# A change to a kernel

A Trainium2 kernel in raw Bass. Each change is traced through the code before it is run; then its result is given, and at the end why.

## The inputs

From the reference program:

~~~python
D_MODEL = 1024
BATCH = 1
SEQ = 256
DEPTH = 2
CHUNK = 64
GDN_HEADS = 8
GDN_DK = 128
GDN_DV = 128
GDN_CONV = 4
GDN_QK = GDN_HEADS * GDN_DK
GDN_V = GDN_HEADS * GDN_DV
GDN_IN = 2 * GDN_QK + 2 * GDN_V + 2 * GDN_HEADS
GDN_DT_MIN = 1e-3
GDN_DT_MAX = 1e-1
S5_GROUP = 16
S5_GROUPS = D_MODEL // S5_GROUP
S5_STATE = 64
S5_DT_MIN = 1e-3
S5_DT_MAX = 1e-1
D_FF = 11 * D_MODEL // 4
N_EXPERTS = 8
TOP_K = 2
D_FF_EXPERT = D_FF // 2
N_EVEN = (DEPTH + 1) // 2
N_ODD = DEPTH // 2
ALPHA = (2 * DEPTH) ** 0.25
BETA_INIT = (8 * DEPTH) ** -0.25
LN_EPS = 1e-5
NORM_EPS = 1e-6
DEPTH_2 = 1
PLE_DIM = 256
CONV_WIDTH = D_MODEL // 2
CONV_HEADS = 8
CONV_K = 3
SGU_WIDTH = D_MODEL // 2
SGU_HEADS = 8
SGU_HEAD_DIM = SGU_WIDTH // SGU_HEADS
CHUNK_2 = 128
MIX_WIDTH = CONV_WIDTH + SGU_WIDTH
IN_PROJ_WIDTH = 3 * CONV_WIDTH + 2 * SGU_WIDTH
N_GROUPS = 4
EXPERTS_PER_GROUP = 8
TOP_K_INNER = 2
D_EXPERT = D_MODEL // 2
EPS = 1e-6
_drawn_inputs = setup_inputs
def setup_inputs(seed=0):
    out = dict(first_inputs(seed))
    for name, value in second_inputs(seed + 1).items():
        if name != "x":
            out[name + "_2"] = value
    return out
def setup_inputs(seed=0):
    import zlib
    import numpy as np
    out = dict(_drawn_inputs(seed))
    spreads = {}
    factors = {'gdn_norm_g': 2.873,
     's5_lam_re': 8.0,
     's5_b_re': 3.083,
     's5_c_re': 3.142,
     'moe_b_router': 8.0,
     'g_sgu_2': 3.185,
     'b_group_2': 6.615,
     'b_router_2': 3.582,
     'g_ple_2': 7.891}
    for name, (base, spread) in spreads.items():
        noise = np.random.default_rng([zlib.crc32(name.encode()), seed]).standard_normal(out[name].shape)
        drawn = base * np.exp(spread * noise) if base else spread * noise
        out[name] = jnp.asarray(drawn.astype(out[name].dtype))
    for name, factor in factors.items():
        out[name] = (out[name] * factor).astype(out[name].dtype)
    return out
~~~

## The kernel

This version passes the check below. Parts that the changes do not touch are left out, as marked.

~~~python
from contextlib import ExitStack
from typing import NamedTuple
import numpy as np
import concourse.bass as bass
from concourse import mybir
F32 = mybir.dt.float32
F32R = mybir.dt.float32r
I32 = mybir.dt.int32
U32 = mybir.dt.uint32
ALU = mybir.AluOpType
ACT = mybir.ActivationFunctionType
AX = mybir.AxisListType
P = 128
SEQ, D = 256, 1024
HALVES, DC = SEQ // P, D // P
# ... lines 16 to 22 stand in the diff
STEP = 2
NSTEP = SEQ // STEP
FF_E = 1408
FF_BLOCKS = (4, 4, 3)
EXPERTS, SLOTS1 = 8, 128
GROUPS2, PER_GROUP = 4, 8
EXPERTS2 = GROUPS2 * PER_GROUP
PACK, SLOTS2, FF2 = 2, 64, 512
PACKS = EXPERTS2 // PACK
CONV2_TAPS, CW, SGU_HEADS = 3, 512, 8
ALPHA = 4.0 ** 0.25
LN_EPS, NORM_EPS = 1e-5, 1e-6
UNIT = 4096
RING = 3
# ... lines 37 to 45 left out
        self.sem, self.n = sem, 0
# ... lines 47 to 50 left out
def program(nc, I, out, upto="all"):
    ctx = ExitStack()
    with ctx:
# ... lines 54 to 56 left out
        def sem(name):
            if name not in sems:
                sems[name] = ctx.enter_context(nc.semaphore(name))
            return sems[name]
        xres = sb("xres", [P, HALVES, D])
        consts = sb("consts", [P, 18, P])
# ... lines 63 to 69 left out
        bank = [psum[:, i, :] for i in range(8)]
# ... lines 71 to 86 left out
        stats = cs(HALVES, 2, 6)
        mv = cs(HALVES, 2)
        rstd = cs(HALVES, 1)
# ... lines 90 to 100 left out
        g_cols = cs(3, DC)
# ... lines 102 to 107 left out
        w_r2, b_r2 = cr(DC, GROUPS2 + EXPERTS2), cr(GROUPS2 + EXPERTS2)
# ... lines 109 to 111 left out
        with nc.sbuf_tensor("sb_ring", [P, RING, UNIT], F32) as ring, \
                nc.sbuf_tensor("sb_xT", [P, DC, SEQ], F32) as xT, \
                nc.sbuf_tensor("sb_lnp", [P, 2, D], F32) as lnp, \
                nc.sbuf_tensor("sb_work", [P, WORK], F32) as work:
            pass
        ring_r = sb("ring_r", [P, RING, UNIT], F32R)
        xT_r = sb("xT_r", [P, DC, SEQ], F32R)
        lnp_r = sb("lnp_r", [P, 2, D], F32R)
        with nc.sbuf_tensor("sb_below_k0", [P, K0_AT], F32), \
                nc.sbuf_tensor("sb_k0_r", [P, D], F32R) as k0_r, \
                nc.sbuf_tensor("sb_below_ffn", [P, FFN_R_AT - K0_AT - D], F32), \
                nc.sbuf_tensor("sb_ffn_r", [P, 3 * D + 2 * SEQ], F32R) as ffn_r:
            pass
        with nc.sbuf_tensor("sb_below_gx", [P, GX_AT], F32), \
                nc.sbuf_tensor("sb_gx_r", [P, 4 * D], F32R) as gx_r, \
                nc.sbuf_tensor("sb_below_gw", [P, GW_AT - GX_AT - 4 * D], F32), \
                nc.sbuf_tensor("sb_gw_r", [P, 3, D], F32R) as gw_r:
# ... lines 129 to 134 left out
        S5_TMP, X2_AT, EXTRA_AT = 21664, 3 * D, 17920
# ... lines 136 to 139 left out
        x2_low = rounded("x2_low", X2_AT, DC, SEQ)
        y2_low = rounded("y2_low", X2_AT + DC * SEQ, DC, SEQ)
        ple_high = rounded("ple_high", EXTRA_AT, 3, D)
        ple_low = rounded("ple_low", 0, DC, SEQ)
        y2_high = rounded("y2_high", X2_AT + 2 * DC * SEQ, DC, SEQ)
# ... lines 145 to 151 stand in the diff
        out_even = rounded("out_even", XN_AT, 2, D)
        selT_packs = rounded("selT_packs", SEL_AT + 2 * HALVES * P + SEQ + 512, 2, SEQ)
# ... lines 154 to 156 left out
        with nc.sbuf_tensor("sb_spare", [P, UNIT], F32) as spare:
            pass
        s5_in_high = sb("s5_in_high", [P, 4, D], F32R)
        def bc(ap, axis, n):
            a = ap.unsqueeze(axis)
            shape = list(a.shape)
            shape[axis] = n
            return a.to_broadcast(shape)
# ... lines 165 to 170 left out
        x6_high, x6_low = x1_high, lnp_r
# ... lines 172 to 174 left out
        dve_link = Chain(sem("dve_link"))
        NLOADS = 10
        def phase(n):
            return 4 * (1 + BARRIERS.index(n))
        def phase_end(eng, n):
            eng.drain().then_inc(sem("phase_done"), 1)
            eng.wait_ge(sem("phase_done"), phase(n))
        def mm(o, lhsT, rhs, start=True, stop=True, **kw):
            return nc.tensor.matmul(o, lhsT, rhs, start=start, stop=stop, **kw)
        TSTAGE = {0: 0, 1: 1, 2: 2, 4: 3, 5: 4, 6: 5}
        D_S5IN, D_GLU, D_WIN2, D_WOUT2, D_PLE, D_END = 0, 8, 24, 44, 52, 60
        WOUT2_ORDER = ((0, 0), (0, 1), (1, 0), (1, 1), (0, 2), (0, 3), (1, 2), (1, 3))
# ... lines 187 to 199 left out
        def dn_piece(tile, p):
            u, i = dn_place(p)
            w = tile[:, u % RING, :].rearrange("p (k n) -> p k n", k=DC)
            return w[:, :, i * P:(i + 1) * P] if dn_columns(p) else w[:, 2 * i:2 * i + 2, :]
        def dn_buffer(p):
            t = s5_in_high if p < D_GLU else glu_high if p < D_WIN2 else mix_high if p < D_PLE else ple_high
            return t[:, p % 3, :].rearrange("p (k n) -> p k n", k=DC if dn_columns(p) else 2)
# ... lines 207 to 209 left out
                act.wait_ge(sem("dense_used"), p - 2)
# ... lines 211 to 214 left out
             .then_inc(sem("dense_low"), 1)
        def dn_columns_tensor(pe, p, o, xh, xlo):
            pe.wait_ge(sem("dense_low"), p + 1)
            wh_, wl_ = dn_buffer(p), dn_piece(ring_r, p)
# ... lines 219 to 222 left out
            ins.then_inc(sem("dense_used"), 1)
        def dn_rows_tensor(pe, p, o, xh, xlo):
            pe.wait_ge(sem("dense_low"), p + 1)
            i = dn_place(p)[1]
            wh_, wl_ = dn_buffer(p), dn_piece(ring_r, p)
            for h in range(HALVES):
                t = slice(h * P, (h + 1) * P)
                for k in range(2):
                    kk = 2 * i + k
                    mm(o[h], xh[:, kk, t], wh_[:, k, :], kk == 0, False)
                    mm(o[h], xlo[:, kk, t], wh_[:, k, :], False, False)
                    ins = mm(o[h], xh[:, kk, t], wl_[:, k, :], False, kk == DC - 1)
            ins.then_inc(sem("dense_used"), 1)
        def norm_stats(v, n, y, h, j, ins):
            dve_link(v, ins)
            ins = v.bn_stats(stats[:, h, j, :], y[:, h, 512 * j:512 * j + 512])
            if j == 1:
                row_moments(v, n, h, ins)
# ... lines 241 to 244 left out
        def row_moments(v, n, h, ins):
            dve_link(v, ins)
            dve_link(v, v.bn_aggr(mv[:, h, :], stats[:, h, :, :].rearrange("p a b -> p (a b)")))
            if n >= 4:
                dve_link(v, v.scalar_tensor_tensor(mv[:, h, 1:2], mv[:, h, 0:1], mv[:, h, 0:1], mv[:, h, 1:2], ALU.mult, ALU.add))
            dve_link(v, v.tensor_scalar(rtmp[:, h, :], mv[:, h, 1:2], LN_EPS if n < 4 else NORM_EPS, None, ALU.add))
            v.reciprocal(rtmp[:, h, :], rtmp[:, h, :]).then_inc(sem("var_inv"), 1)
        def rows_at(n):
            return 4 * ROWS_WRITTEN.index(n)
# ... lines 254 to 261 left out
                v.wait_ge(sem("rstd_ready"), 2 * n + h + 1)
                for f in quarters:
                    v.scalar_tensor_tensor(xn[:, h, f], xn[:, h, f], rstd[:, h, :], lnp[:, 1, f], ALU.mult, ALU.add)\
                     .then_inc(sem("rows_normed"), 1)
                return
            v.wait_ge(sem("rstd_ready"), 2 * n + h + 1)
            if n < 7:
                v.tensor_scalar(xn[:, h, :], y[:, h, :], rstd[:, h, :], None, ALU.mult).then_inc(sem("rows_normed"), 2)
            else:
                v.scalar_tensor_tensor(xn[:, h, :], y[:, h, :], rstd[:, h, :], lnp[:, 0, :], ALU.mult, ALU.mult)\
                 .then_inc(sem("rows_normed"), 2)
        def norm_vector(v, n, y, xn):
            for h in range(HALVES):
                norm_half(v, n, y, xn, h)
            v.wait_ge(sem("rows_normed"), rows_at(n) + 4)
        def norm_scalar(act, n):
            for h in range(HALVES):
                norm_root(act, n, h)
        def norm_root(act, n, h):
            act.wait_ge(sem("var_inv"), 2 * n + h + 1)
            act.activation(rstd[:, h, :], rtmp[:, h, :], ACT.Sqrt).then_inc(sem("rstd_ready"), 1)
        def turn_bank(n, h, q):
            return bank[2 * h + q if n == 0 else 4 + 2 * h + q]
        def turn_half(pe, n, xn, h):
            for q in range(2):
                rows = max(m for m in ROWS_WRITTEN if m <= n)
                pe.wait_ge(sem("rows_normed"), rows_at(rows) + 2 * h + (q + 1 if rows < 4 else 2))
                for c in range(4):
                    ins = pe.transpose(turn_bank(n, h, q)[:, c * P:(c + 1) * P],
                                       xn[:, h, (4 * q + c) * P:(4 * q + c + 1) * P], ident)
                ins.then_inc(sem("turned"), 1)
# ... lines 293 to 297 left out
            pe.wait_ge(sem("xT_ready"), 4 * (t + 1))
            if n in (0, 1):
                pe.wait_ge(sem("xl_ready"), 4 * (n + 1))
        def turn_evacuate(eng, n, gain, dst=None):
            for h in range(HALVES):
                turn_half_evacuate(eng, n, gain, dst, h)
# ... lines 304 to 306 left out
                eng.wait_ge(sem("turned"), 4 * t + 2 * h + q + 1)
# ... lines 308 to 313 left out
                ins.then_inc(sem("xT_ready"), 1)
# ... lines 315 to 325 left out
        S = cw(HEADS, P)
# ... lines 327 to 337 left out
        def bank3(b):
            return bank[b][:, :].rearrange("p (i c) -> p i c", i=HD)
# ... lines 340 to 394 left out
        def gdn_tensor(pe):
            for c in range(QKV):
# ... lines 397 to 399 left out
                wh_, wl_, o = gd_buffer(c), gd_piece(ring_r, c), bank[c % 4][:, 0:SEQ]
# ... lines 401 to 409 left out
            for j in range(2):
                if j == 1:
                    pe.wait_ge(sem("gates_vector"), 2)
                for i in range(4):
                    s = QKV + 4 * j + i
                    gd_split(pe, s)
                    wh_, wl_ = gd_buffer(s), gd_piece(ring_r, s)
                    for h in range(HALVES):
                        o, t = bank[4 + 2 * j + h][:, :], slice(h * P, (h + 1) * P)
                        for k in range(2):
                            kk = 2 * i + k
# ... lines 421 to 450 left out
            for G in range(NGRP):
# ... lines 452 to 468 left out
                for i in range(HD):
                    for c, r in enumerate(CH):
                        kk = kT[:, h0 + i, h * P + CHUNK * c:h * P + CHUNK * (c + 1)]
# ... lines 472 to 834 left out
                    v.wait_ge(sem("xT_ready"), 2 * h + q + 1)
# ... lines 836 to 913 left out
        def ffn_tensor(pe):
# ... lines 915 to 938 left out
            for h in range(HALVES):
                t = slice(h * P, (h + 1) * P)
                for s in range(FF_LAST, FF_PIECES):
# ... lines 942 to 945 left out
                    wh_, wl_, hh, hl = ff_buffer(s), ff_piece(ring_r, s), ff_hh[:, f % 3, :], ff_hl[:, f % 3, :]
# ... lines 947 to 998 left out
        def ffn_vector(v):
# ... lines 1000 to 1017 left out
            for h in range(HALVES):
                v.wait_ge(sem("ffn_used"), FF_LAST + h + 1)
                for j in range(2):
                    xs = xres[:, h, 512 * j:512 * j + 512]
# ... lines 1022 to 1027 left out
                    v.wait_ge(sem("xT_ready"), 4 + 2 * h + q + 1)
# ... lines 1029 to 1242 left out
                act.wait_ge(sem("dense_used"), D_S5IN + c + 1)
# ... lines 1244 to 1258 left out
                    act.wait_ge(sem("dense_used"), D_GLU + 8 * j + 8)
# ... lines 1260 to 1268 left out
        def s5_vector(v):
# ... lines 1270 to 1280 left out
            def summed(z):
                B = rotb[z % 2]
                v.wait_ge(sem("s5_pre"), z + 1)
                v.tensor_tensor(B[:, 0], B[:, 0], B[:, 1], ALU.add)
                v.tensor_tensor(B[:, 2], B[:, 2], B[:, 3], ALU.subtract).then_inc(sem("s5_turned"), 1)
# ... lines 1286 to 1334 left out
            for j in range(2):
                for h in range(HALVES):
# ... lines 1337 to 1339 left out
                    xs = xres[:, h, 512 * j:512 * j + 512]
# ... lines 1341 to 1355 left out
        ew = Carver(work, 0, WORK)
        xeT = ew(DC, P)
        assert ew.at == SEL_AT
        sel = ew(HALVES, P)
        selg = ew(HALVES, P)
        selT = ew(SEQ)
        e_silu = [ew(512) for _ in range(2)]
        e_hid = ew(512)
        assert ew.at == TURNED_AT
# ... lines 1365 to 1373 stand in the diff
        topi = ew(HALVES, 8)
        oh = ew(2, HALVES, 8)
        gw = ew(HALVES, 8)
        ohG = ew(HALVES, 4)
        gexp = ew(HALVES, 4)
        mask1, comb1 = ew(HALVES, EXPERTS), ew(HALVES, EXPERTS)
# ... lines 1380 to 1393 left out
        def logits_tensor(pe, n):
            t, m = TSTAGE[n], 0 if n == 2 else 1
            w, ne = (w_r1, w_r2)[m], (EXPERTS, GROUPS2 + EXPERTS2)[m]
            pe.wait_ge(sem("router_loaded"), 64)
            for h in range(HALVES):
                pe.wait_ge(sem("xT_ready"), 4 * t + 2 * h + 2)
                for k in range(DC):
                    ins = mm(bank[h][0:ne, 0:P], w[:, k, :], xT[:, k, h * P:(h + 1) * P], k == 0, k == DC - 1)
                ins.then_inc(sem("logits_ps"), 1)
            for h in range(HALVES):
                pe.wait_ge(sem("logitsT_done"), 2 * m + h + 1)
                ins = pe.transpose(bank[2][:, ne * h:ne * (h + 1)], lgT[0:ne, h * P:(h + 1) * P], ident[0:ne, 0:ne])
            ins.then_inc(sem("logits_ps"), 1)
        def logits_scalar(act, n):
            m = 0 if n == 2 else 1
            ne = (EXPERTS, GROUPS2 + EXPERTS2)[m]
            for h in range(HALVES):
                act.wait_ge(sem("logits_ps"), 3 * m + h + 1)
                act.activation(lgT[0:ne, h * P:(h + 1) * P], bank[h][0:ne, 0:P], ACT.Copy).then_inc(sem("logitsT_done"), 1)
# ... lines 1413 to 1438 left out
        moe_end = ew.at
# ... lines 1440 to 1512 left out
        def moe1_tensor(pe):
# ... lines 1514 to 1538 left out
            def up(e, name, o):
                n = FF_BLOCKS[int(name[1])] * P
                slots = slice(P * (e % 2), P * (e % 2) + P)
                for ab in range(2):
                    i = 2 * M1_STREAM.index(name) + ab
                    pe.wait_ge(sem("m1_split"), NH * e + i + 1)
                    for k in range(DC // 2):
                        kk = DC // 2 * ab + k
# ... lines 1547 to 1574 left out
            pe.wait_ge(sem("rows_split"), 1)
# ... lines 1576 to 1633 left out
        def moe1_scalar(act):
# ... lines 1635 to 1642 left out
            def outputs(e):
                if e < EXPERTS:
                    act.wait_ge(ped, M1_PE[e - 1, "d2b"])
                for i in range(2):
                    if e == EXPERTS:
                        act.wait_ge(ped, M1_PE[LAST_EXPERT, ("d2a", "d2b")[i]])
                    act.activation(OUT_HIGH[(e - 1) % 2][:, 512 * i:512 * i + 512], bank[4 + i][:, :], ACT.Copy,
                                   scale=gate_slot[:, (e - 1) % 2:(e - 1) % 2 + 1]).then_inc(step, 1)
# ... lines 1651 to 1658 left out
            def turned(e, b):
                act.wait_ge(ped, M1_PE[e, f"t{b}"])
                act.activation(hth[:, b % 2, 0:FF_BLOCKS[b], :], bank3(6 if b == 0 else 7)[:, 0:FF_BLOCKS[b], :], ACT.Copy)\
                   .then_inc(step, 1)
            act.activation(x1_high[:, :, :], xres[:, :, :], ACT.Copy).then_inc(sem("rows_high"), 1)
# ... lines 1664 to 1711 left out
        def moe1_vector(v):
# ... lines 1713 to 1715 left out
            v.wait_ge(sem("logits_ps"), 3)
# ... lines 1717 to 1721 left out
            v.wait_ge(sem("rows_high"), 1)
            v.tensor_tensor(x1_low, xres[:, :, :], x1_high[:, :, :].bitcast(F32), ALU.subtract).then_inc(sem("rows_split"), 1)
# ... lines 1724 to 1743 left out
            def combined(e, *parts):
                for i in parts:
                    v.wait_ge(ped, M1_PE[e, f"c{i}"])
                    xs = xres[:, i // 2, 512 * (i % 2):512 * (i % 2) + 512]
# ... lines 1748 to 1758 left out
            def turned(e, b):
                n = FF_BLOCKS[b]
                v.wait_ge(actd, M1_ACT[e, f"th{b}"])
                v.tensor_tensor(htl[:, b % 2, 0:n, :], bank3(6 if b == 0 else 7)[:, 0:n, :],
                                hth[:, b % 2, 0:n, :].bitcast(F32), ALU.subtract).then_inc(step, 1)
# ... lines 1764 to 1828 left out
        M2_RING = {6: U_MOE2 - 3, 7: U_MOE2 - 2, 8: U_MOE2 - 1}
# ... lines 1830 to 1870 left out
        def packs_bank(i, first):
            return bank[(6, 7, 3, 2 if first else 6)[i]]
# ... lines 1873 to 1878 stand in the diff
                for c in range(2):
                    d = slice((2 * i + c) * P, (2 * i + c + 1) * P)
                    for h in range(HALVES):
                        mm(o[:, 2 * P * c:2 * P * (c + 1)], x6_high[:, h, d], sel_pair[:, h, :], h == 0, False)
                        ins = mm(o[:, 2 * P * c:2 * P * (c + 1)], x6_low[:, h, d], sel_pair[:, h, :], False, h == HALVES - 1)
# ... lines 1884 to 1904 left out
            def down_last():
                units = [unit(LAST_PACK, UP_UNITS + j).rearrange("p (e c n) -> p e c n", e=PACK, c=DOWN_C) for j in range(DOWN_UNITS)]
                for n in range(2):
                    for c in range(4):
                        for e in range(PACK):
                            r = slice(SLOTS2 * e, SLOTS2 * (e + 1))
                            ins = mm(bank[4 + n][r, :], e_hidT[:, c, r], units[c // DOWN_C][:, e, c % DOWN_C, 512 * n:512 * n + 512],
                                     c == 0, c == 3)
# ... lines 1913 to 1925 stand in the diff
                up(g, 1)
                if g > 0:
# ... lines 1928 to 1965 left out
                for c in range(4):
                    w = unit(g, UP_UNITS + c // DOWN_C).rearrange("p (e c n) -> p e c n", e=PACK, c=DOWN_C)
                    for n in range(2):
                        for e in range(PACK):
                            r = slice(SLOTS2 * e, SLOTS2 * (e + 1))
                            ins = mm(bank[4 + n][r, :], e_hidT[:, c, r], w[:, e, c % DOWN_C, 512 * n:512 * n + 512], c == 0, c == 3)
                    ins.then_inc(step, 1)
            flag = over_flag(pe, 1)
# ... lines 1974 to 1983 stand in the diff
                act.wait_ge(ped, M2_PE[g, f"x{i}"])
                for c in range(2):
                    q = 2 * i + c
                    ins = act.activation(xe_packs[q // 4][:, q % 4, :], packs_bank(i, g < 0)[:, 2 * P * c:2 * P * (c + 1)], ACT.Copy,
                                         scale=g_cols[:, 1, q:q + 1])
                ins.then_inc(step, 1)
            def outputs(g):
# ... lines 1991 to 1993 left out
                for i in range(2):
                    if g == PACKS:
# ... lines 1996 to 2002 stand in the diff
                if g > 0:
                    outputs(g)
# ... lines 2005 to 2008 left out
                if even:
                    act.wait_ge(ped, M2_PE[g, "st"])
                    act.activation(selT_packs[:, :, :], bank[3][:, :].rearrange("p (o t) -> p o t", o=2), ACT.Copy).then_inc(step, 1)
                    act.wait_ge(ped, M2_PE[g, "gs"])
                    act.activation(gate_slot, bank[6][:, 0:2], ACT.Copy).then_inc(step, 1)
                if more:
                    for i in range(4):
# ... lines 2016 to 2026 stand in the diff
            dve_link(v, v.tensor_tensor(ohG[:, :, :], bc(iota[:, 0:GROUPS2], 1, HALVES),
                                        topi[:, :, 0:1].to_broadcast([P, HALVES, GROUPS2]), ALU.is_equal))
            in_group = ohG[:, :, :].unsqueeze(3).to_broadcast(by_group)
            own_logits = comb2[:, :, :].rearrange("p h (g e) -> p h g e", g=GROUPS2)
            dve_link(v, v.tensor_tensor(own_logits, lg[:, :, GROUPS2:GROUPS2 + EXPERTS2].rearrange("p h (g e) -> p h g e", g=GROUPS2),
                                        in_group, ALU.mult))
            dve_link(v, v.tensor_reduce(lgE[:, :, :], comb2[:, :, :].rearrange("p h (g e) -> p h e g", g=GROUPS2), AX.X, ALU.add))
            pick_vector(v, lgE)
# ... lines 2035 to 2042 stand in the diff
                ins = v.tensor_scalar(rank2[:, 0:PACKS, h, :], mask2[:, h, :].rearrange("p (g e) -> p g e", e=PACK), 1.0, None, ALU.subtract)
            dve_link(v, ins)
# ... lines 2045 to 2057 left out
            def combined(g):
                for i in range(4) if g < PACKS else (0, 2, 1, 3):
                    v.wait_ge(ped, M2_PE[g, f"c{i}"])
                    xs = xres[:, i // 2, 512 * (i % 2):512 * (i % 2) + 512]
                    v.tensor_tensor(xs, xs, combine_bank(i), ALU.add).then_inc(step, 1)
# ... lines 2063 to 2194 left out
        def overflow_vector(v, n, flag=None):
# ... lines 2196 to 2198 left out
            with v.If((over_flag(v, n) if flag is None else flag) == 1):
                v.tensor_scalar(iota_over, iota, float(OVER_FIRST[n] + 1), None, ALU.add).then_inc(step, 1)
                with v.Fori(0, OVER_EXPERTS[n]) as it:
# ... lines 2202 to 2208 left out
                    for b, nch in enumerate(OVER_BLOCKS[n]):
# ... lines 2210 to 2213 left out
                        v.tensor_copy(e_hidT[:, 0:nch, :], bank3(2)[:, 0:nch, :]).then_inc(step, 1)
# ... lines 2215 to 2223 left out
        NC2 = CW // P
# ... lines 2225 to 2232 left out
        r_cols, r_cols2 = mw(SEQ), mw(SEQ)
        vst = mw(HALVES, 6)
# ... lines 2235 to 2244 stand in the diff
        assert mw.at <= EXTRA_AT, mw.at
        ple_g = ug.rearrange("p a b -> p (a b)")[:, 0:512]
        ple_t = vg.rearrange("p a b -> p (a b)")[:, 0:512]
        def x2_round(act, n):
            t = TSTAGE[n]
            for h in range(HALVES):
                for q in range(2):
                    o = (slice(None), slice(4 * q, 4 * q + 4), slice(h * P, (h + 1) * P))
                    act.wait_ge(sem("xT_ready"), 4 * t + 2 * h + q + 1)
                    act.activation(xT_r[o], x2_whole[o], ACT.Copy).then_inc(sem("x_rounded"), 1)
        def x2_split(v, n, *halves):
            m = 0 if n == 4 else 1
            for h in halves or range(HALVES):
                for q in range(2):
                    o = (slice(None), slice(4 * q, 4 * q + 4), slice(h * P, (h + 1) * P))
                    v.wait_ge(sem("x_rounded"), 10 * m + 2 * h + q + 1)
                    v.tensor_tensor(x2_low[o], x2_whole[o], xT_r[o].bitcast(F32), ALU.subtract).then_inc(sem("x_split"), 1)
        def mix2_tensor(pe):
            pe.wait_ge(sem("x_split"), 4)
            for j in range(3):
# ... lines 2265 to 2267 left out
                if j == 0:
# ... lines 2269 to 2271 left out
                    ins.then_inc(sem("side_ps"), 1)
            for j in range(2):
                if j == 1:
                    pe.wait_ge(sem("c_done"), NC2)
                o = tuple(bank[6 + h if j == 0 else h][:, :] for h in range(HALVES))
                if j == 0:
                    pe.wait_ge(sem("side_kept"), 2)
                for i in range(4):
                    dn_rows_tensor(pe, D_WIN2 + 12 + 4 * j + i, o, xT_r, x2_low)
            def mixed():
                pe.wait_ge(sem("z2_done"), NC2)
# ... lines 2283 to 2295 left out
            pe.wait_ge(sem("x_split"), 4 + NC2)
            for p, (j, i) in enumerate(WOUT2_ORDER):
                if p == 2:
                    mixed()
                    pe.wait_ge(sem("gelu2_done"), HALVES)
                if p == 3:
# ... lines 2302 to 2316 stand in the diff
        def mix2_scalar(act):
            mix2_loads(act)
            for c in range(NC2):
                dn_high(act, D_WIN2 + 3 + c)
                if c == 0:
                    norm_scalar(act, 4)
                act.wait_ge(sem("dense_used"), D_WIN2 + 2 * (c // 2) + 2)
                act.activation(cT[:, c, :], bank[c // 2][:, SEQ * (c % 2):SEQ * (c % 2) + SEQ], ACT.Copy).then_inc(sem("c_done"), 1)
            for p in range(D_WIN2 + 7, D_WIN2 + 17):
                dn_high(act, p)
            for c in range(NC2):
                act.wait_ge(sem("conv2_done"), c + 1)
                act.activation(y2_high[:, c, :], ycT[:, c, :], ACT.Copy).then_inc(sem("x_rounded"), 1)
            dn_high(act, D_WIN2 + 17)
            dn_high(act, D_WIN2 + 18)
            for j in range(2):
                for h in range(HALVES):
                    act.wait_ge(sem("dense_used"), D_WIN2 + 16 + 4 * j)
                    act.activation((ug, vg)[j][:, h, :], bank[6 + h if j == 0 else h][:, :], ACT.Gelu_apprx_tanh,
                                   scale=rstd[:, h, :]).then_inc(sem("gelu2_done"), 1)
# ... lines 2337 to 2342 left out
            for p in range(D_WOUT2 + 2, D_WOUT2 + 6):
                dn_high(act, p)
            for h in range(HALVES):
                act.wait_ge(sem("ys_ps"), h + 1)
# ... lines 2347 to 2357 stand in the diff
            dn_low(v, D_WIN2 + 3)
            for h in range(HALVES):
                v.wait_ge(sem("rstd_ready"), 2 * 4 + h + 1)
                v.tensor_scalar(r_diag[:, h, :], ident, rstd[:, h, :], None, ALU.mult).then_inc(sem("mix2_operand"), 1)
            v.memset(zT[:, :, 0:CONV2_TAPS - 1], 0.0)
            v.wait_ge(sem("mix2_loaded"), 32)
            v.tensor_tensor(wsT[:, :, :], wsT[:, :, :], bc(upto_t, 1, SGU_HEADS), ALU.mult).then_inc(sem("mix2_operand"), 1)
            for p in range(D_WIN2 + 4, D_WIN2 + 8):
                dn_low(v, p)
            v.wait_ge(sem("side_ps"), 1)
            v.tensor_copy(r_cols, bank[6][:, 0:SEQ]).then_inc(sem("side_kept"), 1)
            v.wait_ge(sem("side_kept"), 1)
            v.tensor_tensor(r_cols2, r_cols, bank[6][:, 0:SEQ], ALU.mult).then_inc(sem("side_kept"), 1)
            for c in range(NC2):
                dn_low(v, D_WIN2 + 8 + c)
                v.wait_ge(sem("c_done"), c + 1)
                v.wait_ge(sem("side_kept"), 2)
                dve_link(v, v.tensor_tensor(cT[:, c, :], cT[:, c, :], r_cols2, ALU.mult))
                v.wait_ge(sem("dense_used"), D_WIN2 + NC2 + 2 * (c // 2) + 2)
                v.tensor_tensor(zT[:, c, CONV2_TAPS - 1:], cT[:, c, :], bank[2 + c // 2][:, SEQ * (c % 2):SEQ * (c % 2) + SEQ],
                                ALU.mult).then_inc(sem("z2_done"), 1)
            v.wait_ge(sem("z2_done"), NC2)
            for c in range(NC2):
# ... lines 2381 to 2386 left out
                v.wait_ge(sem("dense_used"), D_WIN2 + 2 * NC2 + 2 * (c // 2) + 2)
# ... lines 2388 to 2390 left out
            for c in range(NC2):
                v.wait_ge(sem("x_rounded"), 4 + c + 1)
                v.tensor_tensor(y2_low[:, c, :], ycT[:, c, :], y2_high[:, c, :].bitcast(F32), ALU.subtract).then_inc(sem("x_split"), 1)
# ... lines 2394 to 2411 left out
            for p in range(D_WOUT2 + 3, D_WOUT2 + 6):
                dn_low(v, p)
            for h in range(HALVES):
                v.wait_ge(sem("x_rounded"), 8 + h + 1)
                v.tensor_tensor(y2_low[:, NC2:, h * P:(h + 1) * P], bank3(h), y2_high[:, NC2:, h * P:(h + 1) * P].bitcast(F32),
# ... lines 2417 to 2441 stand in the diff
        def sums_tensor(pe):
            for i in QUARTERS:
                pe.wait_ge(sem("m2_dve"), M2_DVE[PACKS, f"c{i}"])
                for c in range(4):
                    ins = pe.transpose(combine_bank(i)[:, c * P:(c + 1) * P],
                                       xres[:, i // 2, 512 * (i % 2) + c * P:512 * (i % 2) + (c + 1) * P], ident)
                ins.then_inc(sem("turned"), 1)
        def sums_evacuate(v):
            for m, i in enumerate(QUARTERS):
                v.wait_ge(sem("turned"), 4 * TSTAGE[6] + m + 1)
                v.tensor_tensor(quarter(ple_whole, i), combine_bank(i).rearrange("p (c t) -> p c t", c=4),
                                bc(g_cols[:, 2, 4 * (i % 2):4 * (i % 2) + 4], 2, P), ALU.mult).then_inc(sem("xT_ready"), 1)
        def sums_round(act):
            for m, i in enumerate(QUARTERS):
                act.wait_ge(sem("xT_ready"), 4 * TSTAGE[6] + m + 1)
                act.activation(quarter(xT_r, i), quarter(ple_whole, i), ACT.Copy).then_inc(sem("x_rounded"), 1)
        def sums_split(v):
            for m, i in enumerate(QUARTERS):
                v.wait_ge(sem("x_rounded"), 10 + m + 1)
                v.tensor_tensor(quarter(ple_low, i), quarter(ple_whole, i), quarter(xT_r, i).bitcast(F32), ALU.subtract)\
                 .then_inc(sem("x_split"), 1)
        def ple_tensor(pe):
            pe.wait_ge(sem("x_split"), 14)
# ... lines 2465 to 2467 left out
        def ple_scalar(act):
# ... lines 2469 to 2473 left out
            for i in range(4):
                act.wait_ge(sem("dense_used"), D_PLE + 4 + 4 * (i // 2))
                if i >= 1:
                    act.wait_ge(sem("ple_done"), i)
                act.activation(ple_g, bank[4 + i][:, :], ACT.Sigmoid, scale=rstd[:, i % 2, :]).then_inc(sem("ple_sig"), 1)
            norm_scalar(act, 7)
        def ple_vector(v):
            v.wait_ge(sem("dense_low"), D_PLE + 2)
# ... lines 2482 to 2486 left out
            v.wait_ge(sem("side_kept"), 2 + 4)
            for i in range(4):
# ... lines 2489 to 2493 left out
                xs = xres[:, h, 512 * j:512 * j + 512]
# ... lines 2495 to 2497 left out
        LAST = {"gdn": 1, "ffn": 2, "s5": 3, "moe1": 4, "mix2": 5, "moe2": 6, "all": 7}[upto]
# ... lines 2499 to 2501 left out
        def _(sp):
# ... lines 2503 to 2507 left out
            def released(u):
                if u < 0:
                    return
                if u < U_Z:
                    sp.wait_ge(sem("qkv_ps"), 4 * (u + 1))
                elif u < U_WOUT:
                    sp.wait_ge(sem("z_ps"), 2 * (u - U_Z + 1))
                elif u < U_FFN:
                    sp.wait_ge(sem("wout_ps"), 3 + u - U_WOUT)
                elif u < U_S5IN:
                    last = max(s for s in range(FF_PIECES) if ff_unit(s) == u)
                    sp.wait_ge(sem("ffn_used"), last + 1 if last < FF_LAST else FF_PIECES)
                elif u < U_GLU:
                    sp.wait_ge(sem("dense_used"), D_S5IN + 4 * (u - U_S5IN + 1))
                elif u < U_MOE1:
                    sp.wait_ge(sem("dense_used"), D_GLU + 4 * (u - U_GLU + 1))
                elif u < U_WIN2:
                    sp.wait_ge(sem("m1_split"), 2 * (u - U_MOE1 + 1))
                elif u < U_WOUT2:
                    sp.wait_ge(sem("dense_used"), D_WIN2 + 4 * (u - U_WIN2 + 1))
                elif u < U_MOE2:
                    sp.wait_ge(sem("dense_used"), D_WOUT2 + 6 + 2 * (u - U_WOUT2))
# ... lines 2530 to 2550 left out
            if LAST >= 2:
                for u in range(U_FFN, U_S5IN):
                    e, i = divmod(u - U_FFN, 9)
                    if u == U_FFN + RING:
                        sp.wait_ge(sem("phase_done"), phase(1))
# ... lines 2556 to 2583 left out
            def pack_load(n):
                g, j = divmod(n, UNITS_PACK)
                src = I["moe2_up"][g, j] if j < UP_UNITS else I["moe2_down"][g, j - UP_UNITS]
                sp.dma_start(home2(n), src).then_inc(sem(f"m2_loaded{n % HOMES2}"), 16)
            if LAST >= 5:
                dense_phase(U_WIN2, 5)
                dense_phase(U_WOUT2, 2)
                sp.wait_ge(sem("phase_done"), phase(4))
# ... lines 2592 to 2605 stand in the diff
                    pack_load(n)
                overflow_sync(sp, 1)
            if LAST >= 7:
                for u in (U_PLE + 1, U_PLE + 2):
                    home = [i for i in M2_RING if M2_RING[i] % RING == u % RING][0]
# ... lines 2611 to 2614 left out
            for h in range(HALVES):
                sp.wait_ge(sem("rows_normed"), rows_at(nst) + 2 * h + 2)
# ... lines 2617 to 2619 left out
        def _(pe):
# ... lines 2621 to 2626 left out
            if LAST >= 3:
# ... lines 2628 to 2630 left out
                phase_end(pe, 3)
            if LAST >= 4:
                moe1_tensor(pe)
                overflow_tensor(pe, 0)
                turn_tensor(pe, 4, xres)
# ... lines 2636 to 2642 stand in the diff
            if LAST >= 7:
                ple_tensor(pe)
        @block.scalar
        def _(act):
# ... lines 2647 to 2653 left out
            if LAST >= 4:
# ... lines 2655 to 2657 left out
                    dn_high(act, p)
                norm_scalar(act, 3)
                x2_round(act, 4)
# ... lines 2661 to 2667 stand in the diff
                for p in range(D_PLE, D_PLE + 2):
                    dn_high(act, p)
                sums_round(act)
                dn_high(act, D_PLE + 2)
            if LAST >= 7:
                ple_scalar(act)
        @block.vector
        def _(v):
# ... lines 2676 to 2682 left out
            if LAST >= 4:
                flag = moe1_vector(v)
                overflow_vector(v, 0, flag)
                for h in range(HALVES):
                    row_sums(v, 3, xres, h)
                for h in range(HALVES):
                    norm_half(v, 3, xres, xres, h)
                turn_evacuate(v, 4, g_cols[:, 0, :], x2_whole)
                x2_split(v, 4, 1)
# ... lines 2692 to 2698 stand in the diff
                sums_split(v)
            if LAST >= 7:
                ple_vector(v)
        @block.gpsimd
        def _(g):
            gdn_gpsimd(g)
            phase_end(g, 1)
            if LAST >= 3:
                phase_end(g, 3)
            if LAST >= 4:
                for p in range(D_WIN2, D_WIN2 + 3):
# ... lines 2710 to 2717 stand in the diff
def kernel(**inputs):
    import concourse.bacc as _bacc
# ... lines 2720 to 2722 left out
    I = {name: nc.dram_tensor(name, a.shape, F32, kind="ExternalInput").ap() for name, a in arrays.items()}
# ... lines 2724 to 2826 left out
~~~

## The check

Each version is built for the chip and then run in the instruction-level simulator with its race detector on. The run must end, and the outputs must be finite and agree with the reference within bounds. A version can fail by a data race, a semaphore race, a deadlock, NaN or inf, wrong values, a read of memory that it has not written, or a refusal by the build. The simulator fills memory that was never written with NaN and refuses most reads of bytes that still belong to an earlier tile.

## Change 1, to the kernel above

~~~diff
--- before.py
+++ after.py
@@ -16,7 +16,7 @@
 HEADS, CHUNK = 8, 64
 QKV = 3 * HEADS
 TAPS = 4
-BARRIERS = (1, 3, 4, 5, 6)
+BARRIERS = (1, 3, 4)
 ROWS_WRITTEN = (0, 1, 2, 3, 5, 7)
 S5_GROUPS, S5_STATE, S5_CH = 64, 64, 16
 PAIRS = S5_GROUPS // 2
@@ -145,7 +145,7 @@
         SEL_AT = DC * P
         TURNED_AT = SEL_AT + 2 * HALVES * P + SEQ + 3 * 512
         OUT_AT = TURNED_AT + 4 * P
-        XN_AT = OUT_AT + D + HALVES * D
+        XN_AT = OUT_AT + D
         sel_pair = rounded("sel_pair", SEL_AT, HALVES, 2 * P)
         selT_pair = rounded("selT_pair", TURNED_AT, 2, SEQ)
         out_odd = rounded("out_odd", OUT_AT, D)
@@ -1365,9 +1365,9 @@
         e_hidT = ew(4, P)
         assert ew.at == OUT_AT
         e_out = ew(D)
-        yacc = ew(HALVES, D)
         assert ew.at == XN_AT
         xn = ew(HALVES, D)
+        emb = ew(HALVES, D)
         lg = ew(HALVES, 40)
         lgE = ew(HALVES, 8)
         top = ew(HALVES, 8)
@@ -1873,6 +1873,8 @@
         xe_packs = [xeT.rearrange("p c s -> p (c s)").rearrange("p (c s) -> p c s", c=4), e_out.rearrange("p (c s) -> p c s", c=4)]
         def moe2_tensor(pe):
             rank_tensor(pe, 1, mask2, EXPERTS2)
+            pe.wait_ge(sem("side_kept"), 2 + 1)
+            emb_tensor(pe, 1, 0)
             step, actd, dved = sem("m2_pe"), sem("m2_act"), sem("m2_dve")
             def dispatch(i, first=False):
                 o = packs_bank(i, first)
@@ -1913,13 +1915,17 @@
                         if c % 2 == 1:
                             ins.then_inc(step, 1)
             pe.wait_ge(dved, M2_DVE[-1, "s1"])
-            pe.wait_ge(sem("rows_split"), 2)
+            pe.wait_ge(sem("rows_split"), 1 + HALVES)
             for i in range(4):
                 dispatch(i, True)
+            pe.wait_ge(sem("side_kept"), 2 + 2)
+            emb_tensor(pe, 1, 1)
             for g in range(PACKS):
                 even, more = g % 2 == 0, g % 2 == 1 and g < LAST_PACK
                 if even:
                     pe.wait_ge(actd, M2_ACT[g - 1, "xh3"])
+                if g == 0:
+                    pe.wait_ge(sem("side_kept"), 2 + 4)
                 if g > 0:
                     pe.wait_ge(dved, M2_DVE[g - 1, "h"])
                 up(g, 0)
@@ -1974,10 +1980,14 @@
             combine(LAST_PACK)
             return flag
         def moe2_scalar(act):
-            act.activation(x6_high[:, :, :], xn[:, :, :], ACT.Copy).then_inc(sem("rows_high"), 1)
+            act.wait_ge(sem("logits_ps"), 3 + HALVES)
+            for h in range(HALVES):
+                act.activation(x6_high[:, h, :], xres[:, h, :], ACT.Copy, scale=rstd[:, h, :]).then_inc(sem("rows_high"), 1)
             act.wait_ge(sem("group_max"), 1)
             for h in range(HALVES):
                 act.activation(gexp[:, h, :], lg[:, h, 0:GROUPS2], ACT.Exp, bias=gw[:, h, 4:5]).then_inc(sem("group_exp"), 1)
+            emb_scalar(act, 0, 0)
+            emb_scalar(act, 0, 1)
             top2_scalar(act, 1)
             step, ped, dved = sem("m2_act"), sem("m2_pe"), sem("m2_dve")
             def gathered(g, i):
@@ -1996,7 +2006,10 @@
                         act.wait_ge(ped, M2_PE[LAST_PACK, ("d1", "d3")[i]])
                     act.activation(out_even[:, 0, 512 * i:512 * i + 512], bank[4 + i][:, :], ACT.Copy,
                                    scale=gate_slot[:, (g - 1) % 2:(g - 1) % 2 + 1]).then_inc(step, 1)
+            emb_scalar(act, 1, 0)
             for i in range(4):
+                if i == 2:
+                    emb_scalar(act, 1, 1)
                 gathered(-1, i)
             for g in range(PACKS):
                 even, more = g % 2 == 0, g % 2 == 1 and g < LAST_PACK
@@ -2016,11 +2029,16 @@
                         gathered(g, i)
             outputs(PACKS)
         def moe2_vector(v):
-            v.memset(lgE[:, :, GROUPS2:8], -3.0e38)
-            v.wait_ge(sem("logits_ps"), 6)
-            logits = bank[2][:, 0:HALVES * (GROUPS2 + EXPERTS2)].rearrange("p (h e) -> p h e", h=HALVES)
-            v.tensor_tensor(lgE[:, :, 0:GROUPS2], logits[:, :, 0:GROUPS2], bc(b_r2[:, 0:GROUPS2], 1, HALVES), ALU.add)
-            dve_link(v, v.tensor_tensor(lg[:, :, 0:GROUPS2 + EXPERTS2], logits, bc(b_r2, 1, HALVES), ALU.add))
+            for h in range(HALVES):
+                logits = bank[2 + h][:, 0:GROUPS2 + EXPERTS2]
+                v.wait_ge(sem("logits_ps"), 3 + h + 1)
+                v.wait_ge(sem("rstd_ready"), 2 * 5 + h + 1)
+                if h == 0:
+                    v.memset(lgE[:, :, GROUPS2:8], -3.0e38)
+                v.scalar_tensor_tensor(lgE[:, h, 0:GROUPS2], logits[:, 0:GROUPS2], rstd[:, h, :], b_r2[:, 0:GROUPS2],
+                                       ALU.mult, ALU.add)
+                ins = v.scalar_tensor_tensor(lg[:, h, 0:GROUPS2 + EXPERTS2], logits, rstd[:, h, :], b_r2, ALU.mult, ALU.add)
+            dve_link(v, ins)
             top_vector(v, lgE)
             v.tensor_scalar(gw[:, :, 4:5], top[:, :, 0:1], -1.0, None, ALU.mult).then_inc(sem("group_max"), 1)
             by_group = [P, HALVES, GROUPS2, PER_GROUP]
@@ -2035,8 +2053,10 @@
             dve_link(v, v.tensor_tensor(topi[:, :, :], oh[:, 0], oh[:, 1], ALU.add))
             v.tensor_tensor(mask2[:, :, :].rearrange("p h (g e) -> p h g e", g=GROUPS2),
                             topi[:, :, :].unsqueeze(2).to_broadcast(by_group), in_group, ALU.mult).then_inc(sem("mask_ready"), 1)
-            v.wait_ge(sem("rows_high"), 2)
-            v.tensor_tensor(x6_low[:, :, :], xn[:, :, :], x6_high[:, :, :].bitcast(F32), ALU.subtract).then_inc(sem("rows_split"), 1)
+            for h in range(HALVES):
+                v.wait_ge(sem("rows_high"), 1 + h + 1)
+                v.scalar_tensor_tensor(x6_low[:, h, :], xres[:, h, :], rstd[:, h, :], x6_high[:, h, :].bitcast(F32),
+                                       ALU.mult, ALU.subtract).then_inc(sem("rows_split"), 1)
             v.wait_ge(sem("mask_ready"), 3)
             rank_vector(v, 1, EXPERTS2, mask2)
             for h in range(HALVES):
@@ -2235,10 +2255,8 @@
         vmv = mw(HALVES, 2)
         vrs = mw(HALVES, 1)
         SD = CW // SGU_HEADS
-        assert moe_end + 2 * D + 2 * SEQ <= moe_end + NC2 * (3 * SEQ + CONV2_TAPS - 1)
-        w_ple = work[:, moe_end:moe_end + 2 * D].rearrange("p (k n) -> p k n", k=2)
-        pT = work[:, moe_end + 2 * D:moe_end + 2 * D + 2 * SEQ].rearrange("p (k t) -> p k t", k=2)
-        emb = yacc
+        w_ple = work[:, X2_AT:X2_AT + 2 * D].rearrange("p (k n) -> p k n", k=2)
+        pT = consts[:, 3:7, :].rearrange("p a b -> p (a b)").rearrange("p (k t) -> p k t", k=2)
         ple_whole = work[:, 0:DC * SEQ].rearrange("p (k t) -> p k t", k=DC)
         x2_whole = work[:, X2_AT:X2_AT + DC * SEQ].rearrange("p (k t) -> p k t", k=DC)
         assert X2_AT + 3 * DC * SEQ <= moe_end and s5_tmp_at == S5_TMP, (moe_end, s5_tmp_at)
@@ -2302,15 +2320,45 @@
                     gates_turned()
                 if p == 4:
                     pe.wait_ge(sem("x_split"), 8 + HALVES)
-                dn_rows_tensor(pe, D_WOUT2 + p, (bank[4 + 2 * j][:, :], bank[5 + 2 * j][:, :]), y2_high, y2_low)
+                if p < 6:
+                    dn_rows_tensor(pe, D_WOUT2 + p, (bank[4 + 2 * j][:, :], bank[5 + 2 * j][:, :]), y2_high, y2_low)
+            def last_rows(h):
+                t = slice(h * P, (h + 1) * P)
+                for p in (6, 7):
+                    if h == 0:
+                        pe.wait_ge(sem("dense_low"), D_WOUT2 + p + 1)
+                    wh_, wl_, i = dn_buffer(D_WOUT2 + p), dn_piece(ring_r, D_WOUT2 + p), WOUT2_ORDER[p][1]
+                    for k in range(2):
+                        kk = 2 * i + k
+                        mm(bank[6 + h][:, :], y2_high[:, kk, t], wh_[:, k, :], False, False)
+                        mm(bank[6 + h][:, :], y2_low[:, kk, t], wh_[:, k, :], False, False)
+                        ins = mm(bank[6 + h][:, :], y2_high[:, kk, t], wl_[:, k, :], False, kk == DC - 1)
+                ins.then_inc(sem("dense_used"), 1)
+            def turned(h, q):
+                pe.wait_ge(sem("rows_normed"), rows_at(5) + 2 * q + h + 1)
+                for c in range(4):
+                    ins = pe.transpose(bank[4 + 2 * q + h][:, c * P:(c + 1) * P],
+                                       xres[:, h, 512 * q + c * P:512 * q + (c + 1) * P], ident)
+                ins.then_inc(sem("turned"), 1)
+            NE2 = GROUPS2 + EXPERTS2
+            def logits(h, q):
+                pe.wait_ge(sem("xT_ready"), 4 * TSTAGE[5] + 2 * q + h + 1)
+                for k in range(4 * q, 4 * q + 4):
+                    ins = mm(bank[2 + h][:, 0:NE2], xT[:, k, h * P:(h + 1) * P], w_r2[:, k, :], k == 0, k == DC - 1)
+                if q == 1:
+                    ins.then_inc(sem("logits_ps"), 1)
+            last_rows(0)
+            turned(0, 0)
+            turned(1, 0)
+            last_rows(1)
+            turned(0, 1)
+            logits(0, 0)
+            turned(1, 1)
+            logits(0, 1)
+            logits(1, 0)
+            logits(1, 1)
             emb_tensor(pe, 0, 0)
             emb_tensor(pe, 0, 1)
-            turn_half(pe, 5, xn, 0)
-            emb_tensor(pe, 1, 0)
-            turn_half(pe, 5, xn, 1)
-            emb_tensor(pe, 1, 1)
-            pe.wait_ge(sem("side_kept"), 2 + 4)
-            logits_tensor(pe, 5)
         def mix2_loads(act):
             for name, dst in (("wsT", wsT), ("g_sgu", g_sgu)):
                 act.dma_start(dst, I[name]).then_inc(sem("mix2_loaded"), 16)
@@ -2347,11 +2395,7 @@
                 act.activation(y2_high[:, NC2:, h * P:(h + 1) * P], bank3(h), ACT.Copy).then_inc(sem("x_rounded"), 1)
             for p in range(D_WOUT2 + 6, D_PLE):
                 dn_high(act, p)
-            norm_root(act, 5, 0)
-            emb_scalar(act, 0)
-            norm_root(act, 5, 1)
-            emb_scalar(act, 1)
-            logits_scalar(act, 5)
+            norm_scalar(act, 5)
         def mix2_vector(v):
             for h in range(HALVES):
                 row_sums(v, 4, xres, h)
@@ -2417,25 +2461,40 @@
                                 ALU.subtract).then_inc(sem("x_split"), 1)
             for p in range(D_WOUT2 + 6, D_PLE):
                 dn_low(v, p)
-            for j in range(2):
-                for h in range(HALVES):
-                    v.wait_ge(sem("dense_used"), D_WOUT2 + 6 + 2 * j)
-                    xs = xres[:, h, 512 * j:512 * j + 512]
-                    ins = v.tensor_tensor(xs, xs, bank[4 + 2 * j + h][:, :], ALU.add)
-                    norm_stats(v, 5, xres, h, j, ins)
-            norm_vector(v, 5, xres, xn)
-            turn_evacuate(v, 5, g_cols[:, 1, :])
+            def summed(h, j):
+                v.wait_ge(sem("dense_used"), D_WOUT2 + 6 + (h + 1) * j)
+                xs = xres[:, h, 512 * j:512 * j + 512]
+                v.tensor_tensor(xs, xs, bank[4 + 2 * j + h][:, :], ALU.add).then_inc(sem("rows_normed"), 1)
+            def moments(h, j):
+                v.wait_ge(sem("rows_normed"), rows_at(5) + 2 * j + h + 1)
+                return v.bn_stats(stats[:, h, j, :], xres[:, h, 512 * j:512 * j + 512])
+            def evacuated(h, q):
+                v.wait_ge(sem("turned"), 4 * TSTAGE[5] + 2 * q + h + 1)
+                v.tensor_tensor(xT[:, 4 * q:4 * q + 4, h * P:(h + 1) * P], bank3(4 + 2 * q + h),
+                                bc(g_cols[:, 1, 4 * q:4 * q + 4], 2, P), ALU.mult).then_inc(sem("xT_ready"), 1)
+            summed(0, 0)
+            summed(1, 0)
+            moments(0, 0)
+            moments(1, 0)
+            summed(0, 1)
+            row_moments(v, 5, 0, moments(0, 1))
+            evacuated(0, 0)
+            evacuated(1, 0)
+            summed(1, 1)
+            evacuated(0, 1)
+            ins = moments(1, 1)
+            evacuated(1, 1)
+            row_moments(v, 5, 1, ins)
         def late_loads(act):
             act.dma_start(lnp[:, 0, :], I["g_final"]).then_inc(sem("lnp_loaded"), 16)
         def emb_tensor(pe, j, h):
             pe.wait_ge(sem("p_loaded"), 32)
             for k in range(2):
-                ins = mm(bank[2 * j + h][:, :], pT[:, k, h * P:(h + 1) * P], w_ple[:, k, 512 * j:512 * j + 512], k == 0, k == 1)
+                ins = mm(bank[4 + h][:, :], pT[:, k, h * P:(h + 1) * P], w_ple[:, k, 512 * j:512 * j + 512], k == 0, k == 1)
             ins.then_inc(sem("side_ps"), 1)
-        def emb_scalar(act, j):
-            for h in range(HALVES):
-                act.wait_ge(sem("side_ps"), 1 + 2 * j + h + 1)
-                act.activation(emb[:, h, 512 * j:512 * j + 512], bank[2 * j + h][:, :], ACT.Copy).then_inc(sem("side_kept"), 1)
+        def emb_scalar(act, j, h):
+            act.wait_ge(sem("side_ps"), 1 + 2 * j + h + 1)
+            act.activation(emb[:, h, 512 * j:512 * j + 512], bank[4 + h][:, :], ACT.Copy).then_inc(sem("side_kept"), 1)
         QUARTERS = (0, 2, 1, 3)
         def quarter(t, i):
             return t[:, 4 * (i % 2):4 * (i % 2) + 4, P * (i // 2):P * (i // 2) + P]
@@ -2592,14 +2651,16 @@
                 for n in range(4):
                     pack_load(n)
             if LAST >= 6:
-                sp.wait_ge(sem("x_split"), 4 + NC2)
+                sp.wait_ge(sem("dense_used"), D_WOUT2)
                 sp.dma_start(w_ple, I["w_ple"].rearrange("p (k n) -> p k n", k=2)).then_inc(sem("p_loaded"), 16)
                 sp.dma_start(pT, I["pT"]).then_inc(sem("p_loaded"), 16)
-                for n in M2_RING:
+                released(M2_RING[6])
+                pack_load(6)
+                sp.wait_ge(sem("x_split"), 8 + HALVES)
+                for n in (4, 5):
+                    pack_load(n)
+                for n in (7, 8):
                     released(M2_RING[n])
-                    pack_load(n)
-                sp.wait_ge(sem("phase_done"), phase(5))
-                for n in (4, 5):
                     pack_load(n)
                 for n in range(HOMES2, UNITS2):
                     unit_read(n - HOMES2)
@@ -2636,7 +2697,6 @@
                 phase_end(pe, 4)
             if LAST >= 5:
                 mix2_tensor(pe)
-                phase_end(pe, 5)
             if LAST >= 6:
                 overflow_tensor(pe, 1, moe2_tensor(pe))
                 sums_tensor(pe)
@@ -2661,7 +2721,6 @@
                 phase_end(act, 4)
             if LAST >= 5:
                 mix2_scalar(act)
-                phase_end(act, 5)
             if LAST >= 6:
                 moe2_scalar(act)
                 overflow_scalar(act, 1)
@@ -2692,7 +2751,6 @@
                 phase_end(v, 4)
             if LAST >= 5:
                 mix2_vector(v)
-                phase_end(v, 5)
             if LAST >= 6:
                 overflow_vector(v, 1, moe2_vector(v))
                 sums_evacuate(v)
@@ -2710,8 +2768,6 @@
                     dn_low(g, p)
                 x2_split(g, 4, 0)
                 phase_end(g, 4)
-            if LAST >= 5:
-                phase_end(g, 5)
             if LAST >= 6:
                 for p in range(D_PLE, D_PLE + 2):
                     dn_low(g, p)
~~~

### Trace

1. Hunks in order.
- `BARRIERS` loses 5 and 6.
- `XN_AT` drops by 2048 to 4864. `yacc` goes, and `emb` takes 6912–8960.
- `moe2_tensor` interleaves `emb_tensor(1,*)` and waits on `side_kept`; `rows_split` now needs 3.
- `moe2_scalar` computes `x6_high` from `xres` scaled by `rstd`.
- `moe2_vector` reads logits from banks 2 and 3 and scales by `rstd`; `x6_low` is done per half.
- `w_ple` moves to work 3072–5120 and `pT` to `consts[:, 3:7]`.
- `mix2_tensor` gains `last_rows`, `turned`, `logits`; `mix2_scalar` ends with `norm_scalar(act, 5)`.
- `mix2_vector` gains `summed`, `moments`, `evacuated`.
- Embeddings use banks 4 and 5. Sync reorders pack loads. All `phase_end(…, 5)` calls go.

2. Barrier counts. Phases 1, 3, 4 give 8, 12, 16 − 4 = 4, 8, 12. Every printed `phase(...)` or `phase_end(...)` call uses 1, 3 or 4. No printed line still asks for 5 or 6.

3. Do the last dense pieces accumulate correctly? `WOUT2_ORDER` puts pieces 2, 3, 6, 7 on j=1. Pieces 2 and 3 start banks 6 and 7; `last_rows(h)` continues `bank[6 + h]` with start False and stops at kk = 7. `dense_used` reaches 50 after piece 5, 51 after `last_rows(0)`, 52 after `last_rows(1)`. `summed` waits 50, 50, 51, 52 for (0,0), (1,0), (0,1), (1,1). The release of the second WOUT2 unit asks for 52, so its ring slot is held until both halves have read it.

4. Row, turn and evacuation counts. `rows_at(5)` is 16. `summed` increments give 17, 18, 19, 20 in the order (0,0), (1,0), (0,1), (1,1), matching `2 * q + h + 1`. `turned` gives 17 to 20 in that order, and `evacuated` runs in that order for `xT_ready`. Each transpose overwrites the bank that its `summed` has read, under the `rows_normed` wait.

5. Is `stats` read too early? `row_moments(v, 5, 0, moments(0, 1))` links on the later `bn_stats` of that half. For half 1, `ins = moments(1, 1)` is linked after one further evacuation. Both links are on the last writer, and `moments` waits for the `xres` sum itself. Closed.

6. Logits. lhsT is `xT[:, k, half]`, K=128 by M=128; rhs is 128 by 36; output is [128, 36] in bank 2 + h. `logits_ps` becomes 4 after `logits(0, 1)` and 5 after `logits(1, 1)`; Vector waits 4 and 5. The `scalar_tensor_tensor` has one PSUM tensor, one SBUF tensor and a pointer scalar, which stays within the one-PSUM-input limit. Vector also waits `rstd_ready` 11 and 12.

7. Reuse of work without the barrier. `x2_low` is 3072–5120, `y2_low` 5120–7168, `y2_high` 7168–9216. `w_ple` is loaded after `dense_used` 44, when all 20 WIN2 pieces have been consumed, so `x2_low` is dead. `emb` 6912–8960 and `lg` at 8960 overlap the y2 buffers. Their writers wait `logits_ps`, which follows `last_rows(1)` on TensorE, where matmuls complete in program order. The `lgE` memset moved behind that wait. Closed.

8. Does a gathered pack overwrite `w_ple`? `xe_packs[1]` is `e_out`, 3840–4864, written for i = 2, 3. `if i == 2: emb_scalar(act, 1, 1)` first waits `side_ps` 5, the end of the last `w_ple` read. The overlap is ordered.

9. Embedding cycle. `side_ps` runs 2, 3, 4, 5 and `side_kept` 3, 4, 5, 6. `emb_tensor(1, 0)` waits 3 before rewriting bank 4; `emb_tensor(1, 1)` waits 4 before bank 5; pack 0's `up` waits 6. ScalarE's `emb_scalar(0, *)` needs only TensorE work from mix2, and `group_exp` is released before it. No cycle appears.

10. Sync loads. Pack 6 waits for the last WIN2 unit, 7 for 50, 8 for 52. Packs 4 and 5 wait `x_split` 10, the end of the y2 splits. Their homes, the location of `mix_high`, and the old contents of `consts[:, 3:7]` are left out, so nothing is concluded from them.

11. The new ScalarE read of `rstd`. `mix2_scalar` ends with `norm_scalar(act, 5)`, which runs `act.activation(rstd[:, h, :], rtmp[:, h, :], ACT.Sqrt).then_inc(sem("rstd_ready"), 1)` for both halves. The old text had only PSUM copies, then `phase_end(act, 5)` with its drain, before `moe2_scalar`. Now the next ScalarE lines are `act.wait_ge(sem("logits_ps"), 3 + HALVES)` and an `ACT.Copy` with `scale=rstd[:, h, :]`.

12. Does the `logits_ps` wait order the Sqrt before that read? `logits_ps` = 5 comes from `logits(1, 1)`, which waits `xT_ready` 20 from `evacuated(1, 1)`. That multiplies by `g_cols`, not `rstd`, and neither it nor TensorE waits `rstd_ready`. `row_moments(v, 5, 1, ins)`, which releases the second Sqrt through `var_inv` 12, is issued after `evacuated(1, 1)`. So `logits_ps` can already be 5 when the second Sqrt issues. The two scaled copies may then follow with no wait on `rstd_ready` 11 or 12 and no drain.

13. Is queue order enough? ScalarE is FIFO in issue, but the Trainium skill's Vector engine page reports that a producer's small per-partition result used as the next operation's scalar is read stale without a semaphore, and names a ScalarE accumulator output used as `scale`. That is an accumulator, not this Sqrt output, so it is close support rather than the same case. The kernel's habits agree: `dve_link` and Vector's waits on its own `side_kept` and `rows_normed` guard same-engine reads. In mix2 the Gelu's `rstd` scale has `rstd_ready`, `mix2_operand` and dense work between; here no printed chain exists.

14. Weighing. Counts, shapes and buffer reuse close. What stays open is the ScalarE read of `rstd[:, h, :]` right after ScalarE wrote it: the removed drain was its order and `logits_ps` does not replace it. The forecast is a data race on `rstd`, reported before any value comparison. It would pass if the detector takes ScalarE's own order as sufficient.

Verdict before the run: it fails with a data race (chance of passing: 38 in 100).

### Result

The version failed with a data race.

~~~text
RaceCondition: Single-core race (core 0)
READ(sb_small) without proper synchronization with prior op WRITE(sb_small) which is Activation instruction #665, but this READ is only synchronized with Activation instructions through #664.
Prior Instruction I-11613 : ACT Activation wait:S[var_inv]>=11 out=[dt.float32@sb_small_set+28:[[1400, 128], [1, 1]]] in=[dt.float32@sb_small_set+30:[[1400, 128], [1, 1]], 0, 1, 0] func=ActivationFunctionType.Sqrt  update:S[rstd_ready]++1
Current Instruction I-11617 : ACT Activation wait:S[logits_ps]>=5 out=[dt.float32r@sb_xT_r_set:[[2048, 128], [1, 1024]]] in=[dt.float32@sb_xres_set:[[2048, 128], [1, 1024]], 0, dt.float32@sb_small_set+28:[[1400, 128], [1, 1]], 0] func=ActivationFunctionType.Copy  update:S[rows_high]++1
~~~

## Trying a fix

Steps 11 to 13 found this fault. Activation I-11613, the half-0 Sqrt waiting `var_inv` 11, writes `sb_small` at +28; Copy I-11617 reads it as scale after only `logits_ps` 5. The repair must make ScalarE wait for its own `rstd_ready` 12, which covers both halves, before either scaled copy.

~~~diff
--- before.py
+++ after.py
@@ -1982,4 +1982,5 @@
         def moe2_scalar(act):
             act.wait_ge(sem("logits_ps"), 3 + HALVES)
+            act.wait_ge(sem("rstd_ready"), 2 * 5 + HALVES)
             for h in range(HALVES):
                 act.activation(x6_high[:, h, :], xres[:, h, :], ACT.Copy, scale=rstd[:, h, :]).then_inc(sem("rows_high"), 1)
~~~

Count 12 is reached only when both Sqrt operations of norm 5 have completed, so both scaled copies read finished `rstd` columns. Those operations stand earlier on ScalarE and need only `var_inv` 11 and 12, so no cycle arises. Vector already waits for the same counts. The remaining risk is a second fault behind this race, most likely in the moved pack homes, `pT` or a left-out use of the shared work area. A pass is more likely than not. Chance of passing: 77 in 100.

The patched version passed the check.

The run confirms that a wait on `rstd_ready` removes the reported race; the patched version was not run on a chip. The patch cures the fault but orders slightly more than needed. The cause's "must make ScalarE wait for its own `rstd_ready` 12" is too strong: an explicit drain would serve too, and of that count half 0's copy needs only 11. Its possible overlap with the second Sqrt is given up. No other printed place shows the same slip.

## Why change 1 failed

The deciding rule is the message's: ScalarE's queue order does not count as synchronization for a read of its own earlier output. Before the change this read did not exist. `x6_high` copied `xn`, which Vector computed after its own `rstd_ready` wait, with `phase_end(act, 5)` between.

Harm on a chip is unclear: the Trainium skill measured stale scalars for consecutive operations and saw one intervening Vector operation remove them. Here the half 1 Sqrt stands between.

The trace in hindsight. The forecast was right. Steps 11 and 12 decided it. Step 12 argued from the second Sqrt; the message names the first, and the same missing wait covers both.

Step 14 is false in "the removed drain was its order": before the change ScalarE copied `xn` there and did not read `rstd`. It is also false in "right after ScalarE wrote it": the queue runs Sqrt h0, Sqrt h1, copy h0, copy h1, one operation between each Sqrt and the copy that reads it. Step 11's "The old text had only PSUM copies" omits two `norm_root` calls for stage 5. Step 14's "Counts, shapes and buffer reuse close" goes too far as well: step 10 had left the homes of the moved loads and the old contents of `consts[:, 3:7]` open.

Step 13 leaned on a neighbouring case, and on dense waits partly left out. The patched version's pass settles step 10's unseen homes for the simulator only.

To carry over. When a change makes an engine read what the same engine wrote, as a `scale` or otherwise, check that the read is ordered after that write's completion: by a wait on the semaphore of the write or of a later compute instruction of that engine, by a wait on a chain in which another engine waited for one of these, or by a drain. A wait on a chain that passes through neither the write nor a later instruction of the engine that wrote, as `logits_ps` here, does not order the read.
